# A change to a kernel

A Trainium2 kernel in Tile. Each change is traced through the code before it is run; then its result is given, and at the end why.

## The inputs

From the reference program:

~~~python
D_MODEL = 1024
BATCH = 1
SEQ = 2048
DEPTH = 2
CHUNK = 64
N_EVEN = (DEPTH + 1) // 2
N_ODD = DEPTH // 2
A_WIDTH = D_MODEL // 2
A_HEAD_DIM = 128
A_HEADS = A_WIDTH // A_HEAD_DIM
A_SUB = 8
A_NSUB = CHUNK // A_SUB
B_WIDTH = D_MODEL // 2
B_HEAD_DIM = 64
B_HEADS = B_WIDTH // B_HEAD_DIM
B_DECAY_LORA = 64
B_ICL_LORA = 64
B_VRES_LORA = 32
C_WIDTH = D_MODEL
C_BLOCKS = 4
C_BLOCK_DIM = C_WIDTH // C_BLOCKS
C_CONV = 4
C_POW = 8.0
EVEN_SPLITS = (A_WIDTH, 2 * A_WIDTH, 3 * A_WIDTH, 4 * A_WIDTH, 4 * A_WIDTH + B_WIDTH, 4 * A_WIDTH + 2 * B_WIDTH, 4 * A_WIDTH + 3 * B_WIDTH, 4 * A_WIDTH + 4 * B_WIDTH)
EVEN_COLS = 4 * A_WIDTH + 5 * B_WIDTH
ODD_COLS = 2 * C_WIDTH
DEEPNORM_ALPHA = (2.0 * DEPTH) ** 0.25
DEEPNORM_BETA = (8.0 * DEPTH) ** -0.25
LN_EPS = 1e-5
RMS_EPS = 1e-6
B_GN_EPS = B_HEAD_DIM * 1e-5
kernel_name = 'hybrid_hgrn2_rwkv7_rglru_deepnorm_encoder'
_first_inputs = setup_inputs
_narrow_inputs = setup_inputs
~~~

The reference program's inputs, by name, type and shape:

~~~text
x: float32 [1, 2048, 1024]
c: float32 [1, 1024]
ada_w: float32 [2, 1024, 3072]
ada_b: float32 [2, 3072]
ln_g: float32 [2, 1024]
ln_b: float32 [2, 1024]
ev_w_in: float32 [1, 1024, 4608]
ev_w_out: float32 [1, 1024, 1024]
a_lb_logits: float32 [1, 512]
a_norm_g: float32 [1, 512]
b_mu: float32 [1, 5, 512]
b_w0: float32 [1, 512]
b_w1: float32 [1, 512, 64]
b_w2: float32 [1, 64, 512]
b_a0: float32 [1, 512]
b_a1: float32 [1, 512, 64]
b_a2: float32 [1, 64, 512]
b_kk: float32 [1, 512]
b_ka: float32 [1, 512]
b_rk: float32 [1, 8, 64]
b_gn_g: float32 [1, 512]
b_gn_b: float32 [1, 512]
b_vmu: float32 [0, 512]
b_v0: float32 [0, 512]
b_v1: float32 [0, 512, 32]
b_v2: float32 [0, 32, 512]
od_w_in: float32 [1, 1024, 2048]
od_conv_w: float32 [1, 4, 1024]
od_conv_b: float32 [1, 1024]
od_wa: float32 [1, 4, 256, 256]
od_ba: float32 [1, 4, 256]
od_wx: float32 [1, 4, 256, 256]
od_bx: float32 [1, 4, 256]
od_lam: float32 [1, 1024]
od_w_out: float32 [1, 1024, 1024]
~~~

## The kernel

This version passes the check below. Parts that the changes do not touch are left out, as marked.

~~~python
import math
from contextlib import ExitStack, contextmanager
import numpy as np
import concourse.bacc as bacc
import concourse.bass as bass
import concourse.tile as tile
from concourse import mybir
from concourse.bass_utils import run_bass_kernel_spmd
from concourse.masks import make_identity
from concourse._compat import with_exitstack
F32 = mybir.dt.float32
F32R = mybir.dt.float32r
BF16 = mybir.dt.bfloat16
U8 = mybir.dt.uint8
AF = mybir.ActivationFunctionType
ALU = mybir.AluOpType
AX = mybir.AxisListType
PSUM = bass.MemoryType.PSUM
DRAM = bass.MemoryType.DRAM
P = 128
D = 1024
KT = 8
BLK = 512
SBT = 1024
LEVELS = (32, 16, 8, 4, 2, 1)
ALPHA = math.sqrt(2.0)
DECAY_C = math.exp(-0.5)
INV_STEPS = 6
LN_EXP = "natural_log_exp_and_others"
VEC_FIELDS = (
    ("c", 8),
    ("adb0", 16),
    ("adb1", 16),
    ("a_norm_g", 4),
    ("mu", 20),
    ("w0", 4),
    ("a0", 4),
    ("kk", 4),
    ("ka", 4),
    ("rk", 4),
    ("gn_g", 4),
    ("gn_b", 4),
    ("conv_w", 32),
    ("conv_b", 8),
    ("ba", 8),
    ("bx", 8),
    ("lam", 8),
)
VOFF = {}
_o = 0
for _n, _w in VEC_FIELDS:
    VOFF[_n] = _o
    _o += _w
NVEC = _o
WO0 = (
    (1, "b_kk", 1), (1, "b_m1", 1), (1, "b_ep", 1), (3, "b_bk", 1), (1, "a_b", 1), (1, "a_e", 1), (1, "a_lf", 1),
    (1, "a_kz", 1), (2, "b_zg", 1), (2, "b_bkt", 1), (2, "b_sv", 2),
)
DBG = {}
@with_exitstack
def tile_encoder(
    ctx: ExitStack,
    tc: tile.TileContext,
    xT: bass.AP,
    x: bass.AP,
    vecs: bass.AP,
    ada_w: bass.AP,
    ada_bg: bass.AP,
    ln_g: bass.AP,
    ln_b: bass.AP,
    w_ev: bass.AP,
    w_evo: bass.AP,
    w_zT: bass.AP,
    w1a1: bass.AP,
    w2a2: bass.AP,
    w_od: bass.AP,
    w_gate: bass.AP,
    w_odo: bass.AP,
    out: bass.AP,
):
    nc = tc.nc
    NT = x.shape[0]
    NSB = NT // SBT
    def dbg(name, ap):
        if name in DBG:
            nc.sync.dma_start(DBG[name], ap)
    dram = ctx.enter_context(tc.tile_pool(name="dram", bufs=1, space=DRAM))
    cst = ctx.enter_context(tc.tile_pool(name="cst", bufs=1))
    hp = ctx.enter_context(tc.tile_pool(name="hp", bufs=1))
    wp = ctx.enter_context(tc.tile_pool(name="wp", bufs=4))
    up = ctx.enter_context(tc.tile_pool(name="up", bufs=11))
    sp_ = ctx.enter_context(tc.tile_pool(name="sp", bufs=1))
    pool = [None]
    @contextmanager
    def phase(name):
        before = pool[0]
        with tc.tile_pool(name=name, bufs=1) as p:
            pool[0] = p
            yield
        pool[0] = before
    class _Cur:
        def tile(self, *a, **k):
            return pool[0].tile(*a, **k)
    tp = _Cur()
    ps = ctx.enter_context(tc.tile_pool(name="ps", bufs=1, space=PSUM))
    o_dr = [dram.tile([KT, P, NT], F32, name=f"o_dr{l}") for l in range(2)]
    m_dr = [dram.tile([KT, P, NT], F32, name=f"m_dr{l}") for l in range(2)]
    x1_dr = dram.tile([NT, D], F32, name="x1_dr")
    wf_dr = dram.tile([2, P, KT, P], F32, name="wf_dr")
    gate_dr = [dram.tile([1, D], F32, name=f"gate_dr{l}") for l in range(2)]
    const_phase = phase("start")
    const_phase.__enter__()
    ident = cst.tile([P, P], F32, name="ident")
    make_identity(nc, ident)
    ones = cst.tile([P, 1], F32, name="ones")
    nc.vector.memset(ones, 1.0)
    bones = cst.tile([P, P], F32, name="bones")
    nc.vector.memset(bones, 1.0)
    ones_r = cst.tile([P, P], F32R, name="ones_r")
    nc.vector.tensor_copy(ones_r, bones)
    nc.vector.memset(bones[0:64, 64:128], 0.0)
    nc.vector.memset(bones[64:128, 0:64], 0.0)
    cen = cst.tile([P, P], F32, name="cen")
    nc.vector.scalar_tensor_tensor(out=cen, in0=bones, scalar=-1.0 / 64.0, in1=ident, op0=ALU.mult, op1=ALU.add)
    ident2 = cst.tile([P, 64], F32, name="ident2")
    for i in range(2):
        nc.vector.tensor_copy(ident2[64 * i : 64 * i + 64], ident[64 * i : 64 * i + 64, 64 * i : 64 * i + 64])
    vec = cst.tile([P, NVEC], F32, name="vec")
    nc.sync.dma_start(vec, vecs)
    def V(name, i):
        o = VOFF[name] + i
        return vec[:, o : o + 1]
    def VV(name, n):
        o = VOFF[name]
        return vec[:, o : o + n]
    cond = cst.tile([P, KT], F32, name="cond")
    nc.scalar.activation(cond, VV("c", KT), AF.Silu)
    md = [cst.tile([P, 16], F32, name=f"md{l}") for l in range(2)]
    sh = [m[:, 0:8] for m in md]
    sc1 = [m[:, 8:16] for m in md]
    def mod_add(acc, w, k, first):
        if first:
            nc.vector.tensor_scalar_mul(acc, w, cond[:, k : k + 1])
        else:
            nc.vector.scalar_tensor_tensor(
                out=acc, in0=w, scalar=cond[:, k : k + 1], in1=acc, op0=ALU.mult, op1=ALU.add
            )
    def mod_bias(l, j, pm):
        js = slice(4 * j, 4 * j + 4)
        o = VOFF[f"adb{l}"] + 4 * j
        nc.vector.scalar_tensor_tensor(
            out=md[l][:, js], in0=pm, scalar=0.0 if j < 2 else 1.0, in1=vec[:, o : o + 4], op0=ALU.add, op1=ALU.add
        )
    def mod_cols(l, j, acc, wtile):
        for k in range(KT):
            w = wtile(j, k)
            nc.sync.dma_start(w, ada_w[l, k * P : (k + 1) * P, j * BLK : (j + 1) * BLK])
            mod_add(acc, w, k, first=k == 0)
    def mod_vec(l, j, acc):
        pm = ps.tile([P, 4], F32, name=f"pm{l}_{j}", tag="ta")
        for i in range(4):
            nc.tensor.matmul(pm[:, i : i + 1], acc[:, i * P : (i + 1) * P], ones, start=True, stop=True)
        mod_bias(l, j, pm)
    def mod_gate(l, n, acc):
        pg = ps.tile([P, BLK], F32, name=f"pg{l}_{n}", tag="ta")
        nc.tensor.matmul(pg[0:1], ones, acc, start=True, stop=True)
        gr = up.tile([P, BLK + 3], F32, name=f"gr{l}_{n}", tag="u")[0:1, 0:BLK]
        nc.sync.dma_start(gr, ada_bg[l][:, n * BLK : (n + 1) * BLK])
        nc.vector.scalar_tensor_tensor(out=gr, in0=pg[0:1], scalar=1.0, in1=gr, op0=ALU.add, op1=ALU.add)
        nc.sync.dma_start(gate_dr[l][:, n * BLK : (n + 1) * BLK], gr)
    def mod_start(j):
        acc = [tp.tile([P, BLK], F32, name=f"acc0_{j}_{i}", tag=f"acc{i}", bufs=2) for i in range(2)]
        for k in range(KT):
            w = tp.tile([P, BLK], F32, name=f"adw0_{j}_{k}", tag="adw", bufs=20)
# ... lines 175 to 185 left out
    def x_tile(sb, b, k):
        src = up.tile([P, BLK + 3], F32, name=f"xt{sb}_{b}_{k}", tag="u")[:, 0:BLK]
        t0 = sb * SBT + b * BLK
        nc.sync.dma_start(src, xT[k, :, t0 : t0 + BLK])
        return src
    zw = [tp.tile([P, D], F32, name=f"zw{ct}") for ct in range(4)]
    lw = tp.tile([P, 4, 2, P], F32, name="lw")
# ... lines 193 to 198 left out
    wf = tp.tile([P, 2, KT, P], F32, name="wf")
    for k in range(KT):
        pf = ps.tile([P, 2, P], F32, name=f"pf{k}", tag="mm", bufs=2)
# ... lines 202 to 215 left out
    def late_modulation_steps(l, js):
        wt = ("a_e", "a_lf", "a_w", "a_w")
        for i, j in enumerate(js):
            acc = tp.tile([P, BLK], F32, name=f"acc{l}_{j}", tag=("a_b", "a_kz")[i % 2])
            def wtile(j, k):
                t = wt[k % 4]
                return tp.tile([P, BLK], F32, name=f"adw{l}_{j}_{k}", tag=t, bufs=2 if t == "a_w" else 1)
# ... lines 223 to 228 left out
    smask = cst.tile([P, BLK], BF16, name="smask")
    nc.vector.memset(smask, 1.0)
    nc.vector.memset(smask.rearrange("p (c t) -> p c t", t=64)[:, :, 0:1], 0.0)
    eps_ln = cst.tile([P, 1], F32, name="eps_ln")
    nc.vector.memset(eps_ln, 1e-5)
    eps_rms = cst.tile([P, 1], F32, name="eps_rms")
    nc.vector.memset(eps_rms, 1e-6)
    eps_gn = cst.tile([P, 1], F32, name="eps_gn")
    nc.vector.memset(eps_gn, 64e-5)
    kk_bias = cst.tile([P, 1], F32, name="kk_bias")
    nc.vector.memset(kk_bias, 8.5 * math.log(2.0))
    omu = cst.tile([P, 12], F32, name="omu")
    nc.vector.tensor_scalar(out=omu, in0=VV("mu", 12), scalar1=-1.0, scalar2=1.0, op0=ALU.mult, op1=ALU.add)
    oka = cst.tile([P, 4], F32, name="oka")
    nc.vector.tensor_scalar(out=oka, in0=VV("ka", 4), scalar1=-1.0, scalar2=1.0, op0=ALU.mult, op1=ALU.add)
    bmask = cst.tile([P, P], BF16, name="bmask")
    lmask = cst.tile([P, 6, 32], U8, name="lmask")
    dmask = cst.tile([P, P], U8, name="dmask")
    cv = cst.tile([P, 8], F32, name="cv")
    def mixer_constants():
        tmp = up.tile([P, BLK + 3], F32, name="tmp", tag="u")
# ... lines 250 to 263 left out
        for li, h in enumerate(LEVELS):
# ... lines 265 to 275 left out
            for hf in range(2):
                rows = slice(64 * hf, 64 * hf + 64)
                nc.vector.tensor_copy(lmask[rows, li], mf[rows, 32 * hf : 32 * hf + 32])
        lam = VV("lam", 8)
        nc.scalar.activation(sp[:, 0], lam, AF.Abs)
        nc.scalar.activation(sp[:, 0], sp[:, 0], AF.Exp, scale=-1.0)
        nc.vector.tensor_scalar_add(sp[:, 1], sp[:, 0], 2.0)
# ... lines 283 to 289 left out
        nc.vector.tensor_mul(sp[:, 3], sp[:, 3], sp[:, 0])
        nc.vector.tensor_scalar(out=sp[:, 4], in0=lam, scalar1=-1.0, scalar2=0.0, op0=ALU.mult, op1=ALU.max)
        nc.vector.scalar_tensor_tensor(out=sp[:, 4], in0=sp[:, 3], scalar=2.0, in1=sp[:, 4], op0=ALU.mult, op1=ALU.add)
        nc.vector.tensor_scalar_mul(cv, sp[:, 4], -8.0)
    def ln_exp_after(ins):
        with tc.issue_after(ins.ins), tc.high_priority():
            nc.scalar.preload_act_table_set(LN_EXP)
    def exact_ln(out, in_, after, **kw):
        with tc.high_priority():
            load = nc.scalar.preload_act_table_set("natural_log")
            tc.add_manual_dep(
                load.ins, after.ins.name,
                mybir.DependencyInfo(mybir.DependencyClass.Sync, mybir.DependencyReason.DATA), reason="exact_ln",
            )
            with tc.issue_after(load.ins):
                ln = nc.scalar.activation(out, in_, AF.Ln, **kw)
        ln_exp_after(ln)
    def split(hi, lo, src, eng=None, hi_eng=None):
        (hi_eng or nc.scalar.copy)(hi, src)
        return (eng or nc.vector).tensor_tensor(out=lo, in0=src, in1=hi.bitcast(F32), op=ALU.subtract)
    def h_tiles(key):
        hi = [[hp.tile([P, BLK], F32R, name=f"hh_{key}_{b}_{k}", tag=f"hh{b}{k}") for k in range(KT)] for b in range(2)]
        lo = [[hp.tile([P, BLK], F32R, name=f"hl_{key}_{b}_{k}", tag=f"hl{b}{k}") for k in range(KT)] for b in range(2)]
        return hi, lo
    def prep_h(l, sb, b, k, xt):
        t0 = sb * SBT + b * BLK
        h = tp.tile([P, BLK], F32, name=f"h{l}_{sb}_{b}_{k}", tag=f"h{b}{k}")
# ... lines 317 to 319 left out
        else:
            if k == 0:
                for j in range(4):
                    xt[j] = tp.tile([P, D], F32, name=f"x1_{sb}_{b}_{j}", tag="x1", bufs=6)
                    nc.sync.dma_start(xt[j], x1_dr[t0 + j * P : t0 + (j + 1) * P, :])
            src = ps.tile([P, BLK], F32, name=f"xp{sb}_{b}_{k}", tag=("oa", "yb")[k % 2])
# ... lines 326 to 329 left out
    def make_h(l, sb, pre):
        hi, lo = h_tiles(f"h{l}_{sb}")
        order = [(b, k) for b in range(2) for k in range(KT)]
        if pre is None:
            order.sort(key=lambda o: o[1] // 4)
        for b, k in order:
            if pre is None:
# ... lines 337 to 341 left out
        if pre is None:
            with tc.issue_after(last.ins):
                mixer_constants()
        return hi, lo
    def load_w(src, name, nk=KT, raws=None, ahead=0):
        with tc.high_priority(offset=ahead):
            return split_w(src, name, nk, raws)
    def split_w(src, name, nk, raws):
        wh, wl = [], []
        for i in range(2):
            n = min(4, nk - 4 * i)
            if raws is None:
                raw = wp.tile([P, 4, P], F32, name=f"raw_{name}_{i}", tag="raw", bufs=2)[:, 0:n]
# ... lines 355 to 357 left out
            hi = wp.tile([P, 4, P], F32R, name=f"wh_{name}_{i}", tag="wh")
            lo = wp.tile([P, 4, P], F32R, name=f"wl_{name}_{i}", tag="wl")
# ... lines 360 to 363 left out
    def mm3(pt, ah, al, bh, bl, first, last):
        nc.tensor.matmul(pt, ah, bl, start=first, stop=False)
        nc.tensor.matmul(pt, ah, bh, start=False, stop=False)
        nc.tensor.matmul(pt, al, bh, start=False, stop=last)
    def proj_steps(src, name, hs, evac, w=None, ahead=0):
        wh, wl = w or load_w(src, name, ahead=ahead)
        for b in range(2):
            yield from half_steps(wh, wl, name, hs, b, evac)
    def half_steps(wh, wl, name, hs, b, evac):
        pt = ps.tile([P, BLK], F32, name=f"pp_{name}_{b}", tag="mm", bufs=2)
        for k in range(KT):
            mm3(pt, wh[k], wl[k], hs[0][b][k], hs[1][b][k], k == 0, k == KT - 1)
            if k in (1, 3, 5):
                yield
        evac(b, pt)
        yield
    def proj(*a, **k):
        for _ in proj_steps(*a, **k):
            pass
    def proj_start_steps(ws, hs):
        pts = {}
        for half in range(2):
            for i, (name, (wh, wl), evac) in enumerate(ws):
                for b in range(2):
                    if half == 0:
                        pts[i, b] = ps.tile([P, BLK], F32, name=f"pp_{name}_{b}", tag=("mm", "tb")[i], bufs=2)
# ... lines 390 to 396 left out
    def out_weights(l, sb, w_out, tiles):
        plan = dict(raw={}, wo=([[], []], [[], []]))
        def fetch():
            plan["gb"] = [up.tile([P, BLK + 3], F32, name=f"gb{l}_{sb}_{n}", tag="u")[:, 0:BLK] for n in range(2)]
            todo = [(n, k) for n in range(2) for k in range(KT)]
            for t in tiles():
                for i in range(t.shape[1]):
                    n, k = todo.pop(0)
                    plan["raw"][n, k] = t[:, i]
                    nc.sync.dma_start(t[:, i], w_out[k, :, n * BLK : (n + 1) * BLK])
            for n in range(2):
                nc.sync.dma_start(
                    plan["gb"][n], gate_dr[l][:, n * BLK : (n + 1) * BLK].broadcast_to([P, BLK])
                )
        def half(n):
            for k in range(KT):
                hi, lo = (
                    hp.tile([P, BLK], F32R, name=f"h{c}_wo{l}_{sb}_{n}_{k}", tag=f"h{c}{n}{k}") for c in "hl"
                )
                plan["wo"][0][n].append(hi)
                plan["wo"][1][n].append(lo)
                split(
                    hi, lo, plan["raw"][n, k],
                    nc.gpsimd if n and k in (1, 4) else None,
                    nc.vector.tensor_copy if n and k in (3, 6) else None,
                )
        plan.update(fetch=fetch, half=half)
        return plan
    def out_proj(l, sb, plan, src_x, dst, tail, after):
        wo, gb = plan["wo"], plan["gb"]
        rs, ws = {}, {}
        def load(j):
            t0 = sb * SBT + j * P
            nm = f"{l}_{sb}_{j}"
            rs[j] = tp.tile([P, D], F32, name=f"r_{nm}", tag="r", bufs=3)
            nc.sync.dma_start(rs[j], src_x[t0 : t0 + P, :])
            mh, ml = load_w(m_dr[l][0 : KT - 1, :, t0 : t0 + P].rearrange("k p t -> p k t"), f"mx_{nm}", KT - 1, ahead=100)
            tj = slice(j % 4 * P, (j % 4 + 1) * P)
            mh.append(tail[j // 4][0][:, tj])
            ml.append(tail[j // 4][1][:, tj])
            ws[j] = mh, ml
        def half(j, n):
# ... lines 439 to 441 left out
            pt = ps.tile([P, BLK], F32, name=f"po_{nm}_{n}", tag="mm", bufs=2)
# ... lines 443 to 445 left out
            y = tp.tile([P, BLK], F32, name=f"y_{nm}_{n}", tag="y", bufs=2)
# ... lines 447 to 450 left out
        def norm(j):
# ... lines 452 to 454 left out
            st = tp.tile([P, 2, 6], F32, name=f"st_{nm}", tag="st", bufs=2)
            for n in range(2):
                nc.vector.bn_stats(out=st[:, n], in_=r[:, n * BLK : (n + 1) * BLK])
            mv = tp.tile([P, 4], F32, name=f"mv_{nm}", tag="mv", bufs=2)
# ... lines 459 to 474 left out
        lg = tp.tile([P, D], F32, name=f"lg{l}_{sb}", tag="lg")
        nc.sync.dma_start(lg, ln_g[l].broadcast_to([P, D]))
        lb = tp.tile([P, D], F32, name=f"lb{l}_{sb}", tag="lb")
# ... lines 478 to 485 left out
    def gate_steps(l, sb, hs, wsrc, ct0, order, tail, plan):
        def half(name, dt=F32):
            return up.tile([P, BLK + 3], dt, name=f"{name}_{l}_{sb}", tag="u")[:, 0:BLK]
        t0 = sb * SBT
        def tile_evac(n, k, whole):
            go, oi = {}, {}
            def silu_mul(bs):
                for b in bs:
                    silu = nc.scalar.activation(go[b], go[b], AF.Silu)
                if l == 0:
                    ln_exp_after(silu)
                for b in bs:
                    nc.vector.tensor_mul(go[b], go[b], oi[b])
            def evac(b, pt):
                if b == 0 and l == 0:
                    g2 = tp.tile([P, 2, BLK], F32, name=f"go_{l}_{sb}_{k}", tag=("lr", "sgi")[n % 2])
                    go.update({0: g2[:, 0], 1: g2[:, 1]})
                if l:
                    go[b] = half(f"go{k}_{b}")
                nc.scalar.copy(go[b], pt)
                bs = (range(2) if b else ()) if whole else (b,)
                for j in bs:
                    oi[j] = half(f"oi{k}_{j}")
                    nc.sync.dma_start(oi[j], o_dr[l][k, :, t0 + j * BLK : t0 + (j + 1) * BLK])
                if len(bs):
                    silu_mul(bs)
                if k == order[-1]:
                    hl = [half(f"m{i}_{b}", F32R) for i in range(2)]
                    split(hl[0], hl[1], go[b])
                    tail.append(hl)
                else:
                    for j in bs:
                        nc.sync.dma_start(m_dr[l][k, :, t0 + j * BLK : t0 + (j + 1) * BLK], go[j])
            return evac
        for n, k in enumerate(order[:-2]):
            yield from proj_steps(wsrc[ct0(k)], f"g{l}_{sb}_{k}", hs, tile_evac(n, k, True), ahead=100 * l)
        ws = [load_w(wsrc[ct0(k)], f"g{l}_{sb}_{k}", ahead=100 * l) for k in order[-2:]]
        evacs = [tile_evac(KT - 2 + i, k, False) for i, k in enumerate(order[-2:])]
        plan["fetch"]()
        for b in range(2):
            for i in range(2):
                yield from half_steps(*ws[i], f"g{l}_{sb}_{order[KT - 2 + i]}", hs, b, evacs[i])
            plan["half"](b)
    a_state = [None] * 4
    st_tiles = []
    for i in range(1):
        t = cst.tile([P, BLK], F32, name=f"st_{i}")
        nc.gpsimd.memset(t, 0.0)
        st_tiles.append(t)
    def a_steps(hh, sb, b, us):
        q, z, iv = (us[i][b][:, 0:BLK] for i in range(3))
        nm = f"a{hh}_{sb}_{b}"
        def t2k(tag, bufs=1, dt=F32):
            return tp.tile([P, BLK], dt, name=f"{tag}_{nm}", tag=tag, bufs=bufs)
        e = t2k("a_e")
        nc.scalar.activation(e, z, AF.Abs)
        nc.scalar.activation(e, e, AF.Exp, scale=-1.0)
        nc.scalar.activation(e, e, AF.Ln, bias=1.0)
        lf = t2k("a_lf")
        nc.vector.scalar_tensor_tensor(out=lf, in0=z, scalar=0.0, in1=e, op0=ALU.min, op1=ALU.subtract)
        bb = t2k("a_b")
        nc.vector.tensor_tensor_scan(out=bb, data0=smask, data1=lf, initial=0.0, op0=ALU.mult, op1=ALU.add)
        kz = t2k("a_kz")
        nc.vector.tensor_sub(kz, lf, z)
        kf = t2k("a_e")
        nc.scalar.activation(kf, kz, AF.Exp)
        nc.vector.tensor_sub(kz, kz, bb)
        st = st_tiles[0]
        v128 = lambda t: t.rearrange("p (j two t) -> p j two t", two=2, t=64)
        half = lambda t, h: t.rearrange("p (n two h) -> p n two h", two=2, h=h)
        def decays(li):
            h = LEVELS[li]
            w = tp.tile([P, BLK], F32, name=f"w{li}_{nm}", tag="a_w", bufs=2)
            if h == 1:
                nc.scalar.activation(w, lf, AF.Exp)
            else:
                mid = half(bb, h)[:, :, 0, h - 1 : h].broadcast_to([P, BLK // (2 * h), h])
                nc.vector.tensor_add(half(w, h)[:, :, 0], half(kz, h)[:, :, 0], mid)
                nc.vector.tensor_sub(half(w, h)[:, :, 1], half(bb, h)[:, :, 1], mid)
                nc.scalar.activation(w, w, AF.Exp)
            nc.vector.tensor_mul(half(w, h)[:, :, 1], half(w, h)[:, :, 1], half(q, h)[:, :, 1])
            return kf if h == 1 else w, w
        def scores(lis, ws):
            sc = ps.tile([P, 2, 4, 32], F32, name=f"sc{lis[0]}_{nm}", tag="oa")
# ... lines 570 to 593 left out
        pv = ps.tile([P, BLK], F32, name=f"pv_{nm}", tag="ta")
        for j in range(4):
            nc.tensor.transpose(pv[:, j * P : (j + 1) * P], iv[:, j * P : (j + 1) * P], ident)
        scores((5, 0), (w_5, w_0))
        vt = t2k("a_lf")
        nc.scalar.copy(vt, pv)
        ws = decays(1), decays(2)
        yield 4
        scores((1, 2), ws)
        sc = ps.tile([P, BLK], F32, name=f"scd_{nm}", tag="ta")
# ... lines 604 to 610 left out
        ws = decays(3), decays(4)
        v64 = lambda t: t.rearrange("p (c t) -> p c t", t=64)
        ke = kz
        nc.vector.tensor_add(v64(ke), v64(kz), v64(bb)[:, :, 63:64].broadcast_to([P, 8, 64]))
# ... lines 615 to 621 left out
        s6 = ps.tile([64, 4, 64], F32, name=f"s6_{nm}", tag="ta")
        for j in range(4):
            nc.tensor.matmul(s6[:, j], v128(ke)[:, j, 0], v128(qe)[:, j, 1], start=True, stop=True)
        nc.scalar.copy(v128(st)[0:64, :, 1], s6)
        end = lambda i: v128(eb)[:, :, i, 63:64]
        nc.vector.tensor_mul(v128(ke)[:, :, 0], v128(ke)[:, :, 0], end(1).broadcast_to([P, 4, 64]))
        nc.vector.tensor_mul(v128(qe)[:, :, 1], v128(qe)[:, :, 1], end(0).broadcast_to([P, 4, 64]))
        dec = tp.tile([P, 4, 1], F32, name=f"dec_{nm}", tag="a_dec")
        nc.vector.tensor_mul(dec, end(0), end(1))
        yield 2
        pk = ps.tile([P, BLK], F32, name=f"pk_{nm}", tag="ta")
# ... lines 633 to 637 left out
        pst = ps.tile([P, BLK], F32, name=f"pst_{nm}", tag="ta")
        for j in range(4):
            js = slice(j * P, (j + 1) * P)
            nc.tensor.matmul(pst[:, js], kt[:, js], vt[:, js], start=True, stop=True)
        sx = t2k("a_e")
        s_in = a_state[hh]
        s_out = a_state[hh] = s_in or sp_.tile([P, P], F32, name=f"s_{nm}", tag=f"a_s{hh}")
        states = [s_in] + [sx[:, j * P : (j + 1) * P] for j in range(3)] + [s_out]
        def state_after(j):
            js = slice(j * P, (j + 1) * P)
            if states[j] is None:
                nc.vector.tensor_copy(states[j + 1], pst[:, js])
            else:
                nc.vector.scalar_tensor_tensor(
                    out=states[j + 1], in0=states[j], scalar=dec[:, j], in1=pst[:, js], op0=ALU.mult, op1=ALU.add
                )
        for j in range(3):
            state_after(j)
        yield 2
        po = ps.tile([P, BLK], F32, name=f"po_{nm}", tag="oa")
        for j in range(4):
            js = slice(j * P, (j + 1) * P)
            nc.tensor.matmul(po[:, js], vt[:, js], st[:, js], start=True, stop=states[j] is None)
            if states[j] is not None:
                nc.tensor.matmul(po[:, js], states[j], qe[:, js], start=False, stop=True)
        state_after(3)
        sq = t2k("a_e")
        nc.scalar.activation(sq, po, AF.Square)
        hi = t2k("a_kz", dt=F32R)
        nc.scalar.activation(hi, po, AF.Square)
        lo = t2k("a_b", dt=F32R)
        nc.vector.tensor_tensor(out=lo, in0=sq, in1=hi.bitcast(F32), op=ALU.subtract)
        yield 2
        pss = ps.tile([P, BLK], F32, name=f"pss_{nm}", tag="ta")
        nc.tensor.matmul(pss, ones_r, hi, start=True, stop=False)
        nc.tensor.matmul(pss, ones_r, lo, start=False, stop=True)
        rs = t2k("a_lf")
        nc.scalar.activation(rs, pss, AF.Ln, scale=1.0 / 128.0, bias=eps_rms)
        nc.scalar.activation(rs, rs, AF.Exp, scale=-0.5)
        o = t2k("a_kz")
        nc.vector.scalar_tensor_tensor(out=o, in0=po, scalar=V("a_norm_g", hh), in1=rs, op0=ALU.mult, op1=ALU.mult)
        t0 = sb * SBT + b * BLK
# ... lines 680 to 682 left out
    for i in range(2):
        t = cst.tile([P, 8, 64], F32, name=f"tt_{i}")
        nc.gpsimd.memset(t, 0.0)
        tt_tiles.append(t)
    tt_count = [0]
    xd = cst.tile([P, 8, 32], F32, name="xd")
    nc.gpsimd.memset(xd, 0.0)
    def rate_steps(p, sb, b, lr, sgi_of):
        sgi = sgi_of[p, b] = tp.tile([P, 2, BLK], F32, name=f"sgi_{p}_{sb}_{b}", tag="sgi")
        w2a2_sb = tp.tile([P, P], F32, name=f"w2a2_{p}_{sb}_{b}", tag="w2a2")
        nc.sync.dma_start(w2a2_sb, w2a2[:, p * P : (p + 1) * P])
        yield 2
        ls = slice(b * BLK, (b + 1) * BLK)
        pws = [ps.tile([P, BLK], F32, name=f"pw_{p}_{sb}_{i}_{b}", tag="tb", bufs=2) for i in range(2)]
        for i in range(2):
            rows = slice(64 * i, 64 * i + 64)
            nc.tensor.matmul(pws[i], w2a2_sb[rows], lr[rows, ls], start=True, stop=True)
        for i, bias in enumerate(("w0", "a0")):
            last = nc.scalar.activation(sgi[:, i], pws[i], AF.Sigmoid, bias=V(bias, p))
        ln_exp_after(last)
    def evac_lerp(key, i, p, dst):
        ct = (0, 16 + 4 * i + p)
        def evac(b, pt):
            u = up.tile([P, BLK + 3], F32, name=f"u_{key}_{b}", tag="u")[:, 0:BLK]
            mu = V("mu", 4 * i + p)
            nc.scalar.activation(u, pt, AF.Identity, scale=omu[:, 4 * i + p : 4 * i + p + 1])
            with tc.high_priority(offset=500):
                nc.vector.scalar_tensor_tensor(
                    out=u[:, 1:BLK], in0=pt[:, 0 : BLK - 1], scalar=mu, in1=u[:, 1:BLK], op0=ALU.mult, op1=ALU.add
# ... lines 712 to 716 left out
            cr = sp_.tile([P, 1], F32, name=f"cr_{key}_{b}", tag=f"cr{ct[1]}", bufs=2)
# ... lines 718 to 721 left out
    def b_steps(p, sb, b, us, sgi_of):
# ... lines 723 to 725 left out
        def t2k(tag, bufs=1, dt=F32):
            return tp.tile([P, BLK], dt, name=f"{tag}_{nm}", tag=tag, bufs=bufs)
        v64 = lambda t: t.rearrange("p (c t) -> p c t", t=64)
        ls = slice(b * BLK, (b + 1) * BLK)
        sg = sgi[:, 0]
        icl = sgi[:, 1]
        kkr = t2k("b_kk")
        ep = tp.tile([P, 8, 65], F32, name=f"ep_{nm}", tag="b_ep")
        sq = ep.rearrange("p c t -> p (c t)")[:, 0:BLK]
# ... lines 735 to 737 left out
        pss = ps.tile([P, BLK], F32, name=f"pss_{nm}", tag="tb", bufs=2)
        nc.tensor.matmul(pss, bones, sq, start=True, stop=True)
        m = t2k("b_m1")
        mx = nc.vector.tensor_scalar_max(m, pss, 1e-24)
        exact_ln(m, m, mx, scale=131072.0)
# ... lines 743 to 747 left out
        nc.scalar.activation(ep[:, :, 1:65], v64(cs), AF.Exp, scale=-DECAY_C)
        em = t2k("b_m1")
        nc.scalar.activation(em, cs, AF.Exp, scale=DECAY_C)
        lam = tp.tile([P, 8], F32, name=f"lam_{nm}", tag="b_lam", bufs=2)
        nc.gpsimd.tensor_copy(lam, ep[:, :, 64])
        zr = tp.tile([P, 8, 2, 64], F32, name=f"zr_{nm}", tag="b_zr", bufs=2)
        nc.vector.scalar_tensor_tensor(
# ... lines 755 to 757 left out
        bk = tp.tile([P, 8, 3, 64], F32, name=f"bk_{nm}", tag="b_bk")
# ... lines 759 to 766 left out
        sc = tp.tile([P, 2, 8, P], F32, name=f"zb_{nm}", tag="b_sc", bufs=2)
        msk = bmask.rearrange("p (o c) -> p o c", o=1).broadcast_to([P, 4, P])
        for c4 in range(2):
            yield (6, 2)[c4]
            pscs = [ps.tile([P, 4, P], F32, name=f"psc_{nm}_{hd}_{c4}", tag="tb", bufs=2) for hd in range(2)]
# ... lines 772 to 783 left out
        ad = dram.tile([8, 8, 16, 16], F32, name=f"ad_{nm}", tag="ad", bufs=2)
# ... lines 785 to 787 left out
        ai = tp.tile([P, 16, 16], F32, name=f"ai_{nm}", tag="b_ai")
# ... lines 789 to 791 left out
        pbn = ps.tile([P, BLK], F32, name=f"pbn_{nm}", tag="tb", bufs=2)
        nc.tensor.matmul(pbn, bones, icl, start=True, stop=True)
        sv = tp.tile([P, 8, 2, 64], F32, name=f"sv_{nm}", tag="b_sv", bufs=2)
        pv = ps.tile([P, 8, 64], F32, name=f"pv_{nm}", tag="tb", bufs=2)
# ... lines 796 to 801 left out
        nc.vector.tensor_mul(bv, v, pbn)
        yield 2
        bkt = tp.tile([P, 2, 8, 64], F32, name=f"bkt_{nm}", tag="b_bkt")
        for hd in range(2):
            hs = slice(64 * hd, 64 * hd + 64)
            pk = ps.tile([P, 8, 64], F32, name=f"pk_{nm}_{hd}", tag="tb", bufs=2)
            for c in range(8):
                nc.tensor.transpose(pk[:, c], bk[hs, c, hd : hd + 2].rearrange("p a s -> p (a s)"), ident[hs, hs])
            nc.scalar.copy(bkt[:, hd], pk)
        yield 2
        hds = ((0, slice(0, 64)), (1, slice(64, 128)))
        zg = tp.tile([P, 8, 2, 64], F32, name=f"zg_{nm}", tag="b_zg")
        pzt = ps.tile([P, 8, 64], F32, name=f"pzt_{nm}", tag="tb", bufs=2)
        pg = ps.tile([P, 8, 64], F32, name=f"pg_{nm}", tag="tb", bufs=2)
        for c in range(8):
            for hd, hs in hds:
                nc.tensor.matmul(pzt[hs, c], zr[hs, c, 0], ident[hs, hs], start=True, stop=True)
        for c in range(8):
            for hd, hs in hds:
                ks = slice(64 - 64 * hd, 128 - 64 * hd)
                nc.tensor.matmul(pg[hs, c], sc[ks, hd, c, 0:64], sv[ks, c, hd], start=True, stop=True)
        nc.scalar.copy(zg[:, :, 0], pzt)
        nc.scalar.copy(zg[:, :, 1], pg)
        xt = tp.tile([P, 8, 16], F32, name=f"xt_{nm}", tag="b_xt")
        pr = tp.tile([P, 8 * 16], F32, name=f"pr_{nm}", tag="b_pr")
        nc.gpsimd.memset(ai.rearrange("p s t -> p (s t)")[:, 0:256:17], 1.0)
        nc.gpsimd.memset(xt, 0.0)
        for q in range(2):
            nc.gpsimd.memset(xt.rearrange("p n i -> p (n i)")[64 * q : 64 * q + 64, q:128:18], 1.0)
        for i in range(1, 16):
            n = i // 2 + 1
            pv_ = pr[:, 0 : n * (i + 1)].rearrange("p (n j) -> p n j", j=i + 1)
            av = ai[:, 0 : i + 1, i].rearrange("p (o j) -> p o j", o=1).broadcast_to([P, n, i + 1])
            nc.vector.tensor_mul(pv_, xt[:, 0:n, 0 : i + 1], av)
            nc.vector.tensor_reduce(out=xt[:, 0:n, i], in_=pv_, axis=AX.X, op=ALU.add)
        xd_dr = dram.tile([8, 8, 8, 2, 16], F32, name=f"xd_{nm}", tag="xd", bufs=2)
        for q in range(2):
            nc.sync.dma_start(xd_dr[:, :, :, q].rearrange("kb c n j -> (kb c) n j"), xt[64 * q : 64 * q + 64])
        for kb in range(8):
            o_ = 16 * (kb % 2)
            nc.sync.dma_start(
                xd[16 * kb : 16 * kb + 16, :, o_ : o_ + 16], xd_dr[kb].rearrange("c n q j -> (n q) c j")
            )
        xn = tp.tile([P, 8, 32], F32, name=f"xn_{nm}", tag="b_xn")
        nc.vector.transpose(xn, xd)
        x32 = tp.tile([P, 8, 32], F32, name=f"x32_{nm}", tag="b_ai")
        nc.gpsimd.tensor_copy(x32, xd)
        yield INV_STEPS
        plq = ps.tile([P, 8, 16], F32, name=f"plq_{nm}", tag="tb", bufs=2)
        for c in range(8):
            for hb in range(4):
                rb = slice(32 * hb, 32 * hb + 32)
                o_ = 32 * (hb % 2)
                nc.tensor.matmul(
                    plq[rb, c], sc[rb, hb // 2, c, o_ : o_ + 32], xn[rb, c, 0:16], start=True, stop=True
                )
        lq = tp.tile([P, 8, 16], F32, name=f"lq_{nm}", tag="b_pr")
        nc.scalar.copy(lq, plq)
        yield 2
        pzq = ps.tile([P, 8, 16], F32, name=f"pzq_{nm}", tag="tb", bufs=2)
        for c in range(8):
            for hb in range(4):
                rb = slice(32 * hb, 32 * hb + 32)
                nc.tensor.matmul(
                    pzq[32 * hb : 32 * hb + 16, c], lq[rb, c], xd[rb, c, 16:32], start=True, stop=True
                )
        for hb in range(4):
            nc.scalar.copy(x32[32 * hb : 32 * hb + 16, :, 16:32], pzq[32 * hb : 32 * hb + 16])
        xn = tp.tile([P, 8, 32], F32, name=f"xm_{nm}", tag="b_xn")
        nc.vector.transpose(xn, x32)
        tt = tt_tiles[tt_count[0] % 2]
        tt_count[0] += 1
        for hb in range(4):
            rs_ = slice(32 * hb, 32 * hb + 32)
            o_ = 32 * (hb % 2)
            nc.gpsimd.tensor_copy(tt[rs_, :, o_ : o_ + 32], x32[rs_])
        yield 2
        plx = ps.tile([P, 8, 32], F32, name=f"plx_{nm}", tag="tb", bufs=2)
        for c in range(8):
            for hd in range(2):
                r0 = slice(64 * hd, 64 * hd + 32)
                r1 = slice(64 * hd + 32, 64 * hd + 64)
                nc.tensor.matmul(plx[r1, c], sc[r0, hd, c, 32:64], xn[r0, c], start=True, stop=True)
        lx = tp.tile([P, 8, 32], F32, name=f"lx_{nm}", tag="b_xn")
        for hd in range(2):
            r1 = slice(64 * hd + 32, 64 * hd + 64)
            nc.scalar.copy(lx[r1], plx[r1])
        yield 2
        pz = ps.tile([P, 8, 32], F32, name=f"pz_{nm}", tag="tb", bufs=2)
        for c in range(8):
            for hd in range(2):
                r0 = slice(64 * hd, 64 * hd + 32)
                r1 = slice(64 * hd + 32, 64 * hd + 64)
                nc.tensor.matmul(pz[r0, c], lx[r1, c], x32[r1, c], start=True, stop=True)
        for hd in range(2):
            r0 = slice(64 * hd, 64 * hd + 32)
            nc.scalar.copy(tt[r0, :, 32:64], pz[r0])
        wt = tp.tile([P, 8, 64], F32, name=f"wt_{nm}", tag="b_wt")
        yield 2
        for c4 in range(2):
            cs4 = slice(4 * c4, 4 * c4 + 4)
            pw = ps.tile([P, 4, 2, 64], F32, name=f"pwv_{nm}_{c4}", tag=("yb", "cg")[c4])
            for ci in range(4):
                c = 4 * c4 + ci
                for hd, hs in hds:
                    nc.tensor.matmul(
# ... lines 908 to 914 left out
        for c4 in range(2):
            cs4 = slice(4 * c4, 4 * c4 + 4)
            pm = ps.tile([P, 4, 2, 64], F32, name=f"pmq_{nm}_{c4}", tag=("yb", "cg")[c4])
            for ci in range(4):
                c = 4 * c4 + ci
                for hd, hs in hds:
                    nc.tensor.matmul(pm[hs, ci, 0], wt[hs, c], bkt[hs, hd, c], start=True, stop=True)
                for hd, hs in hds:
                    nc.tensor.matmul(pm[hs, ci, 1], wt[hs, c], sc[hs, hd, c, 64:128], start=True, stop=True)
            nc.vector.tensor_add(
                sc[:, 0, cs4, 0:64], pm[:, :, 0], ident2.rearrange("p (o j) -> p o j", o=1).broadcast_to([P, 4, 64])
            )
            nc.vector.tensor_add(sc[:, 1, cs4, 0:64], pm[:, :, 1], zr[:, cs4, 1])
        yield 2
        st = tp.tile([P, 7, 64], F32, name=f"sb_{nm}", tag="b_st")
        pn = ps.tile([P, 8, 64], F32, name=f"pn_{nm}", tag="cg")
        for c in range(8):
            for hd, hs in hds:
                nc.tensor.matmul(
                    pn[hs, c], bkt[:, hd, c], sv[:, c, hd], start=c == 0, stop=True, skip_group_check=True
                )
        s_new = sp_.tile([P, 64], F32, name=f"s_{nm}", tag=f"b_s{p}", bufs=2)
        states = [b_state[p]] + [st[:, c] for c in range(7)] + [s_new]
        b_state[p] = s_new
        for c in range(8):
            if states[c] is not None:
                for hd, hs in hds:
                    nc.tensor.matmul(
                        pn[hs, c], sc[hs, 0, c, 0:64], states[c][hs], start=False, stop=True, skip_group_check=True
                    )
            nc.vector.tensor_scalar_mul(states[c + 1], pn[:, c], lam[:, c : c + 1])
            yield 1
        py = ps.tile([P, 8, 64], F32, name=f"py_{nm}", tag="yb")
        for c in range(8):
            for hd, hs in hds:
                nc.tensor.matmul(
                    py[hs, c], sv[:, c, hd], sc[:, hd, c, 64:128], start=c == 0, stop=True, skip_group_check=True
                )
        for c in range(8):
            if states[c] is not None:
                for hd, hs in hds:
                    nc.tensor.matmul(
                        py[hs, c], states[c][hs], sc[hs, 1, c, 0:64], start=False, stop=True, skip_group_check=True
                    )
        zf = sc.rearrange("p h c t -> p (h c t)")
        yp = py.rearrange("p c t -> p (c t)")
        sq = zf[:, 0:BLK]
        nc.scalar.activation(sq, yp, AF.Square)
        yield 2
        pvr = ps.tile([P, BLK], F32, name=f"pvr_{nm}", tag="cg")
        nc.tensor.matmul(pvr, bones, sq, start=True, stop=True)
        rs = zf[:, BLK : 2 * BLK]
        nc.scalar.activation(rs, pvr, AF.Ln, scale=1.0 / 64.0, bias=eps_gn)
        nc.scalar.activation(rs, rs, AF.Exp, scale=-0.5)
        y = zf[:, 2 * BLK : 3 * BLK]
        nc.vector.scalar_tensor_tensor(out=y, in0=yp, scalar=V("gn_g", p), in1=rs, op0=ALU.mult, op1=ALU.mult)
        nc.vector.scalar_tensor_tensor(out=y, in0=y, scalar=V("gn_b", p), in1=bv, op0=ALU.add, op1=ALU.add)
        t0 = sb * SBT + b * BLK
        nc.sync.dma_start(o_dr[0][4 + p, :, t0 : t0 + BLK], y)
    c_state = [None] * 8
    def mix_c(g, sb, us):
        wh, wl = load_w(w_gate[g], f"wg{sb}_{g}", ahead=100)
        nm = f"c{g}_{sb}"
        xc = tp.tile([P, 2, SBT], F32, name=f"xc_{nm}", tag="c_x")
        gr = tp.tile([P, 2, SBT], F32, name=f"gr_{nm}", tag="c_gr")
        gi = tp.tile([P, 2, SBT], F32, name=f"gi_{nm}", tag="c_gi")
        for b in range(2):
# ... lines 982 to 984 left out
            for i in range(2):
# ... lines 986 to 996 left out
                hi = tp.tile([P, BLK], F32R, name=f"xh{i}_{nm}_{b}", tag=f"c_h{i}", bufs=2)
                lo = tp.tile([P, BLK], F32R, name=f"xl{i}_{nm}_{b}", tag=f"c_l{i}", bufs=2)
                split(hi, lo, x_)
                xh.append(hi)
                xl.append(lo)
            for i in range(2):
                ct = 2 * g + i
                for gt, t in enumerate((gr, gi)):
                    pt = ps.tile([P, BLK], F32, name=f"pg_{nm}_{b}_{i}_{gt}", tag="tb", bufs=2)
# ... lines 1006 to 1012 left out
        th = tp.tile([P, 2, SBT], F32, name=f"th_{nm}", tag="c_th")
# ... lines 1014 to 1019 left out
        for i in range(2):
            ct = 2 * g + i
            h = tp.tile([P, SBT], F32, name=f"hc{i}_{nm}", tag="c_o", bufs=2)
# ... lines 1023 to 1026 left out
            cs = sp_.tile([P, 1], F32, name=f"cs{i}_{nm}", tag=f"c_s{ct}", bufs=2)
# ... lines 1028 to 1031 left out
    def evac_u(key, ct, nshift, dst):
        def evac(b, pt):
            u = up.tile([P, BLK + 3], F32, name=f"u_{key}_{b}", tag="u")
            nc.scalar.copy(u[:, nshift : nshift + BLK], pt)
            if nshift:
                prev = carry.get(ct)
                if prev is None:
                    nc.gpsimd.memset(u[:, 0:nshift], 0.0)
                else:
                    nc.gpsimd.tensor_copy(u[:, 0:nshift], prev)
                cr = sp_.tile([P, nshift], F32, name=f"cr_{key}_{b}", tag=f"cr{nshift}_{ct[1]}", bufs=2)
                nc.gpsimd.tensor_copy(cr, u[:, BLK : BLK + nshift])
                carry[ct] = cr
            dst[b] = u
        return evac
    def low_rank(sb, hs, lr, w_first):
        l2 = [None, None]
        def evac_shift(b, pt):
            l2[b] = up.tile([P, BLK + 3], F32, name=f"l2_{sb}_{b}", tag="u")[:, 0 : BLK + 1]
            nc.scalar.copy(l2[b][:, 1 : BLK + 1], pt)
            if "lora" not in carry:
                nc.gpsimd.memset(l2[b][:, 0:1], 0.0)
            else:
                nc.gpsimd.tensor_copy(l2[b][:, 0:1], carry["lora"])
            lc = sp_.tile([P, 1], F32, name=f"lc_{sb}_{b}", tag="lc", bufs=2)
            nc.gpsimd.tensor_copy(lc, l2[b][:, BLK : BLK + 1])
            carry["lora"] = lc
        def evac(b, pt):
            lrb = lr[:, b * BLK : (b + 1) * BLK]
            nc.vector.tensor_sub(lrb, pt, l2[b][:, 1 : BLK + 1])
            nc.vector.tensor_add(lrb, lrb, l2[b][:, 0:BLK])
            nc.scalar.activation(lrb[0:64], lrb[0:64], AF.Tanh)
        if sb == 0:
            yield from proj_start_steps(((f"z{sb}_1", w_first[0], evac_shift), (f"z{sb}_0", w_first[1], evac)), hs)
        else:
            yield from proj_steps(wf_dr[1], f"z{sb}_1", hs, evac_shift, w_first[0])
            yield from proj_steps(wf_dr[0], f"z{sb}_0", hs, evac)
    def mix0(sb, hs, w_first):
        lr = tp.tile([P, SBT], F32, name=f"lr{sb}", tag="lr")
        sgi_of, tail = {}, []
        plan = out_weights(0, sb, w_evo, lambda: [
            tp.tile([P, n, BLK], F32, name=f"wo0_{sb}_{i}", tag=tag, bufs=bufs)
            for i, (n, tag, bufs) in enumerate(WO0)
        ])
        ub = [[[None, None] for _ in range(3)] for _ in range(4)]
        ua = [[[None, None] for _ in range(3)] for _ in range(4)]
        def projections():
            yield from low_rank(sb, hs, lr, w_first)
            for g in range(4):
                for i in range(3):
                    key = f"b{sb}_{i}_{g}"
                    yield from proj_steps(w_ev[16 + 4 * i + g], key, hs, evac_lerp(key, i, g, ub[g][i]))
                for i in (1, 2, 0):
                    ct = 4 * i + g
                    key = f"a{sb}_{ct}"
                    yield from proj_steps(w_ev[ct], key, hs, evac_u(key, (0, ct), 0, ua[g][i]))
            yield from gate_steps(
                0, sb, hs, w_ev, lambda k: 12 + k if k < 4 else 28 + k, (0, 1, 2, 4, 5, 6, 3, 7), tail, plan
            )
        tasks = []
        if sb == 0:
            tasks.append((18, late_modulation_steps(0, (4, 5))))
        if sb == NSB - 1:
            tasks.append((18 if NSB > 1 else 36, late_modulation_steps(1, range(6))))
        for g in range(4):
            for b in range(2):
                early = 4 if g == 3 and b else 0
                tasks.append((34 + 48 * g + 24 * b - early, rate_steps(g, sb, b, lr, sgi_of)))
                tasks.append((40 + 48 * g + 24 * b - early, (g, b, b_steps, ub)))
                tasks.append((64 + 48 * g + 24 * b, (g, b, a_steps, ua)))
        tasks = [[at, task] for at, task in tasks]
        steps = projections()
        now = 0
        with tc.manual_schedule(engines={nc.tensor.engine}):
            while tasks or steps is not None:
                if steps is not None and next(steps, "end") == "end":
                    steps = None
                now += 1
                for entry in list(tasks):
                    if entry[0] > now:
                        continue
                    if isinstance(entry[1], tuple):
                        g, b, make, us = entry[1]
                        entry[1] = make(g, sb, b, us[g], sgi_of) if make is b_steps else make(g, sb, b, us[g])
                    wait = next(entry[1], None)
                    if wait is None:
                        tasks.remove(entry)
                    else:
                        entry[0] = now + wait
        return tail, plan
    def mix1(sb, hs, w_first):
        for g in range(4):
            us = [[None, None] for _ in range(2)]
            for i in range(2):
                ct = 2 * g + i
                proj(
                    w_od[ct], f"c{sb}_{ct}", hs, evac_u(f"c{sb}_{ct}", (1, ct), 3, us[i]),
                    w_first[0] if ct == 0 else None, ahead=100,
                )
            mix_c(g, sb, us)
        tail = []
        plan = out_weights(1, sb, w_odo, lambda: [
            tp.tile([P, 4, BLK], F32, name=f"wo1_{sb}_{tag}", tag=tag) for tag in ("c_x", "c_gr", "c_gi", "c_th")
        ])
        for _ in gate_steps(1, sb, hs, w_od, lambda k: 8 + k, range(KT), tail, plan):
            pass
        return tail, plan
    pre, pre_phase = None, const_phase
    order = [(l, sb) for l in range(2) for sb in range(NSB)]
    for i, (l, sb) in enumerate(order):
# ... lines 1142 to 1147 left out
        hs = make_h(l, sb, pre)
# ... lines 1149 to 1151 left out
        pre_phase.__exit__(None, None, None)
        with phase(f"mix{l}_{sb}"):
            tail, wo = (mix0, mix1)[l](sb, hs, w_first)
        pre, pre_phase = {}, phase(f"pre{i}")
        pre_phase.__enter__()
        xt = [None] * 4
        def after(j):
            if i + 1 < len(order):
                tp_out, pool[0] = pool[0], pre_pool
                for n in range(16) if NSB == 1 and j == 7 else () if NSB == 1 else (2 * j, 2 * j + 1):
                    b, k = n // KT, n % KT
                    pre[b, k] = prep_h(*order[i + 1], b, k, xt)
                pool[0] = tp_out
        pre_pool = pool[0]
        with phase(f"out{l}_{sb}"):
            out_proj(l, sb, wo, x1_dr if l else x, out if l else x1_dr, tail, after)
    pre_phase.__exit__(None, None, None)
def lay_out(i):
    f = np.ascontiguousarray
    cols = lambda v, n: np.asarray(v).reshape(n, P).T
    vecs = np.concatenate(
        [
# ... lines 1174 to 1179 left out
            cols(i["b_a0"][0], 4),
            cols(i["b_kk"][0], 4),
            cols(i["b_ka"][0], 4),
            cols(i["b_rk"][0], 4),
# ... lines 1184 to 1192 left out
    )
    tiles = lambda w: f(w.reshape(KT, P, -1, P).transpose(2, 1, 0, 3))
    nt = i["x"].shape[1]
    gates = np.stack([i["od_wa"][0], i["od_wx"][0]], axis=1)
    gates = gates.reshape(4, 2, 2, P, 2, P).transpose(0, 3, 1, 2, 4, 5).reshape(4, P, 8, P)
    return dict(
# ... lines 1199 to 1204 left out
        ln_b=f(i["ln_b"][:, None]),
        w_ev=tiles(i["ev_w_in"][0]),
        w_evo=f(i["ev_w_out"][0].reshape(KT, P, D)),
        w_zT=f(i["ev_w_in"][0][:, 28 * P : 32 * P].T.reshape(4, P, D)),
# ... lines 1209 to 1214 left out
def kernel(**inputs):
    arrays = lay_out({k: np.asarray(v) for k, v in inputs.items()})
    nc = bacc.Bacc("TRN2", target_bir_lowering=False, num_devices=1, dynamic_dma_scratch_size=1024)
    aps = [
        nc.dram_tensor(f"in_{n}_dram", a.shape, mybir.dt.from_np(a.dtype), kind="ExternalInput").ap()
# ... lines 1220 to 1222 left out
    out = nc.dram_tensor("out_0_dram", (nt, D), F32, kind="ExternalOutput").ap()
    with tile.TileContext(nc) as tc:
        tile_encoder(tc, *aps, out)
    r = run_bass_kernel_spmd(nc, [{f"in_{n}_dram": a for n, a in arrays.items()}], core_ids=[0])
    return r.results[0]["out_0_dram"].reshape(1, nt, D)
~~~

## The check

Each version is built for the chip and then run in the instruction-level simulator with its race detector on. The run must end, and the outputs must be finite and agree with the reference within bounds. A version can fail by a data race, a semaphore race, a deadlock, NaN or inf, wrong values, a read of memory that it has not written, or a refusal by the build. The simulator fills memory that was never written with NaN and refuses most reads of bytes that still belong to an earlier tile. Tile gives a tile its slot at its first write; tiles of one tag take their slots in the order in which the code first writes them, while other ready work may be reordered; a deadlock over slots is found when the kernel is built.

## Change 1, to the kernel above

~~~diff
--- before.py
+++ after.py
@@ -53,8 +53,8 @@
     _o += _w
 NVEC = _o
 WO0 = (
-    (1, "b_kk", 1), (1, "b_m1", 1), (1, "b_ep", 1), (3, "b_bk", 1), (1, "a_b", 1), (1, "a_e", 1), (1, "a_lf", 1),
-    (1, "a_kz", 1), (2, "b_zg", 1), (2, "b_bkt", 1), (2, "b_sv", 2),
+    (1, "b_kk", 1), (1, "b_m1", 1), (1, "b_ep", 1), (3, "b_bk", 1), (2, "b_zg", 1), (2, "b_bkt", 1),
+    (2, "b_sv", 2), (2, "b_sv", 2), (1, "b_bv", 2), (1, "b_bv", 2),
 )
 DBG = {}
 @with_exitstack
@@ -88,7 +88,7 @@
     cst = ctx.enter_context(tc.tile_pool(name="cst", bufs=1))
     hp = ctx.enter_context(tc.tile_pool(name="hp", bufs=1))
     wp = ctx.enter_context(tc.tile_pool(name="wp", bufs=4))
-    up = ctx.enter_context(tc.tile_pool(name="up", bufs=11))
+    up = ctx.enter_context(tc.tile_pool(name="up", bufs=15))
     sp_ = ctx.enter_context(tc.tile_pool(name="sp", bufs=1))
     pool = [None]
     @contextmanager
@@ -828,12 +828,15 @@
         nc.gpsimd.memset(xt, 0.0)
         for q in range(2):
             nc.gpsimd.memset(xt.rearrange("p n i -> p (n i)")[64 * q : 64 * q + 64, q:128:18], 1.0)
+        yield 1
         for i in range(1, 16):
             n = i // 2 + 1
             pv_ = pr[:, 0 : n * (i + 1)].rearrange("p (n j) -> p n j", j=i + 1)
             av = ai[:, 0 : i + 1, i].rearrange("p (o j) -> p o j", o=1).broadcast_to([P, n, i + 1])
             nc.vector.tensor_mul(pv_, xt[:, 0:n, 0 : i + 1], av)
             nc.vector.tensor_reduce(out=xt[:, 0:n, i], in_=pv_, axis=AX.X, op=ALU.add)
+            if i == 9:
+                yield 1
         xd_dr = dram.tile([8, 8, 8, 2, 16], F32, name=f"xd_{nm}", tag="xd", bufs=2)
         for q in range(2):
             nc.sync.dma_start(xd_dr[:, :, :, q].rearrange("kb c n j -> (kb c) n j"), xt[64 * q : 64 * q + 64])
@@ -846,7 +849,7 @@
         nc.vector.transpose(xn, xd)
         x32 = tp.tile([P, 8, 32], F32, name=f"x32_{nm}", tag="b_ai")
         nc.gpsimd.tensor_copy(x32, xd)
-        yield INV_STEPS
+        yield INV_STEPS - 2
         plq = ps.tile([P, 8, 16], F32, name=f"plq_{nm}", tag="tb", bufs=2)
         for c in range(8):
             for hb in range(4):
@@ -868,14 +871,15 @@
         for hb in range(4):
             nc.scalar.copy(x32[32 * hb : 32 * hb + 16, :, 16:32], pzq[32 * hb : 32 * hb + 16])
         xn = tp.tile([P, 8, 32], F32, name=f"xm_{nm}", tag="b_xn")
-        nc.vector.transpose(xn, x32)
+        with tc.high_priority(offset=300):
+            nc.vector.transpose(xn, x32)
         tt = tt_tiles[tt_count[0] % 2]
         tt_count[0] += 1
         for hb in range(4):
             rs_ = slice(32 * hb, 32 * hb + 32)
             o_ = 32 * (hb % 2)
             nc.gpsimd.tensor_copy(tt[rs_, :, o_ : o_ + 32], x32[rs_])
-        yield 2
+        yield 4
         plx = ps.tile([P, 8, 32], F32, name=f"plx_{nm}", tag="tb", bufs=2)
         for c in range(8):
             for hd in range(2):
@@ -942,7 +946,8 @@
                     nc.tensor.matmul(
                         pn[hs, c], sc[hs, 0, c, 0:64], states[c][hs], start=False, stop=True, skip_group_check=True
                     )
-            nc.vector.tensor_scalar_mul(states[c + 1], pn[:, c], lam[:, c : c + 1])
+            with tc.high_priority(offset=300):
+                nc.vector.tensor_scalar_mul(states[c + 1], pn[:, c], lam[:, c : c + 1])
             yield 1
         py = ps.tile([P, 8, 64], F32, name=f"py_{nm}", tag="yb")
         for c in range(8):
@@ -1086,7 +1091,7 @@
                     key = f"a{sb}_{ct}"
                     yield from proj_steps(w_ev[ct], key, hs, evac_u(key, (0, ct), 0, ua[g][i]))
             yield from gate_steps(
-                0, sb, hs, w_ev, lambda k: 12 + k if k < 4 else 28 + k, (0, 1, 2, 4, 5, 6, 3, 7), tail, plan
+                0, sb, hs, w_ev, lambda k: 12 + k if k < 4 else 28 + k, (0, 1, 2, 4, 5, 6, 7, 3), tail, plan
             )
         tasks = []
         if sb == 0:
@@ -1098,7 +1103,7 @@
                 early = 4 if g == 3 and b else 0
                 tasks.append((34 + 48 * g + 24 * b - early, rate_steps(g, sb, b, lr, sgi_of)))
                 tasks.append((40 + 48 * g + 24 * b - early, (g, b, b_steps, ub)))
-                tasks.append((64 + 48 * g + 24 * b, (g, b, a_steps, ua)))
+                tasks.append((76 + 48 * g + 24 * b, (g, b, a_steps, ua)))
         tasks = [[at, task] for at, task in tasks]
         steps = projections()
         now = 0
~~~

### Trace

1. The diff in order.
 - `WO0`: the four `a_*` entries go; a second `(2, "b_sv", 2)` and two `(1, "b_bv", 2)` come in.
 - Pool `up` goes from 11 to 15 slots of tag `u`.
 - `b_steps`: `yield 1` before the `for i in range(1, 16)` loop, `yield 1` inside it at `i == 9`, `INV_STEPS - 2`, a raised priority on the second `nc.vector.transpose(xn, x32)`, `yield 4` instead of 2 before `plx`, a raised priority on the state update.
 - `gate_steps` call of layer 0: order ends `7, 3` instead of `3, 7`.
 - `a_steps` tasks start at 76 + 48g + 24b instead of 64.

2. `WO0`. Does the list still hold 16 slices for the 16 (n, k) pairs of `todo`? 1+1+1+3+2+2 = 10, then 2+2+1+1 = 6, so 16; `todo.pop(0)` empties exactly. Are all of them live together? Two `b_sv` tiles on two slots and two `b_bv` tiles on two slots are. A `b_sv` slot is `[P, 8, 2, 64]`, 1024 elements, equal to `[P, 2, BLK]`. The line that allocates `bv` is left out, so its tag and `bufs` are not visible. The tiles are written only by DMA and read by `split`, so nothing on the tensor queue waits for them before `out_proj`.

3. `up`, bufs 15. Each slot is 515 × 4 = 2060 bytes, so growth is about 8 KiB per partition. The pool total cannot be formed, because several tiles are in lines left out. No finding here.

4. Slots of tag `u` under the later `a_steps`. Taking 16 steps for `low_rank`, group g writes its projections from step 16 + 48g, two tiles every 8 steps. `ua[g]` is written at 44, 48, 52, 56, 60, 64 (+48g). The readers now start at 76 and 100. Around step 108 (+48g) the live tiles are 3 of `ua[g]` b=1, 3 of `ub[g+1]` b=1, 3 of `ua[g+1]` b=0 and 2 of b=1, which makes 11, or 14 if `ub[g+1]` b=0 still lingers. With 15 slots the evacuation finds a slot, so `mm` banks do not stall on a reader that stands later on the tensor queue. Four more slots answer the longer hold.

5. The new yields in `b_steps`. `pr`, `xt`, `ai` keep their single slots across the new yields; is anything of another instance between them? The instances are 24 steps apart, 20 for (3,0) to (3,1). From the `b_bkt` transposes at step T the visible yields give 2, 1, 1, 4, 2, 4, 2, 2, 2, so `pn` comes at T+20, or later if the left-out lines 908 to 914 yield. The next `b_bkt` for (3,1) comes at T+20, and (3,0) stands earlier in `tasks`, so its `pn` is traced first at equal `now`. If it were 2 later, only the two `tb` banks of `pk` would be waiting, and `pzt` of (3,1) at T+22 again follows `pn` of (3,0). The circle does not form on either count.

6. Priority on the transpose and on `tensor_scalar_mul(states[c + 1], ...)`. Both remain ordinary traced instructions: `xn` depends on `x32`, whose quarter writes by `nc.scalar.copy` precede it, and `states[c + 1]` depends on `pn`. Priority moves ready work only. Operands are unchanged. This closes on the dependency, not on the timing.

7. The order of reads of `o_dr`. Are the producers traced before `oi` is loaded? Gate projections start at 208; the six whole ones end at 256. The last two evacuate at 260 (k=7, b=0), 264 (k=3, b=0), 268 (k=7, b=1), 272 (k=3, b=1). `a_steps(3, ., 1)` starts at 76+144+24 = 244, leaving 27 steps; its visible yields add up to 10 and others are left out. `b_steps(3, ., 1)` starts at 204; visible yields are 6+2+2+2+1+1+4+2+4+2+2+2+8+2 = 40 against 63 available. Moving k=3 last therefore suits the delayed `a_steps`. The left-out yields keep this from being fully proven, but nothing printed contradicts it.

8. What else depends on the order's last element? In `evac`:
 `if k == order[-1]: hl = [half(f"m{i}_{b}", F32R) ...]; split(hl[0], hl[1], go[b]); tail.append(hl)`
 `else: ... nc.sync.dma_start(m_dr[l][k, :, ...], go[j])`.
 Before the change order[-1] was 7: k = 0..6 went to `m_dr[0]` and k = 7 stayed on chip as `tail`. After it, order[-1] is 3: `m_dr[0]` receives k = 0, 1, 2, 4, 5, 6, 7, and k = 3 becomes `tail`. The diff has no hunk in `out_proj`.

9. Does `out_proj` follow the order by some other route? `load(j)` is printed:
 `load_w(m_dr[l][0 : KT - 1, :, t0 : t0 + P].rearrange("k p t -> p k t"), ..., KT - 1, ahead=100)`, then `mh.append(tail[j // 4][0][:, tj])`.
 Slices 0..6 are read, a fixed range, and `tail` is appended as the eighth. `plan` carries only `raw`, `wo`, `gb`, `fetch`, `half`; no order travels in it. First trip, l=0, sb=0, j=0: k = 0..6, t = 0..127. Slice k=3 is among them.

10. Who writes `m_dr[0][3]`? The tiles are `dram.tile([KT, P, NT], F32, name=f"m_dr{l}")`, one per layer in a pool of one buffer. The only printed writer is the `else` branch of step 8, which k=3 no longer takes: in half b=0 and in half b=1 alike `k == order[-1]` holds. Could an earlier superblock have filled it? sb=0 is the first use, and sb=1 covers other columns and also skips k=3. So `m_dr[0][3, :, 0:2048]` is never written, and the simulator holds NaN there. Nothing waits for it either: a DMA with no writer to depend on simply proceeds, so the run does not hang at this point.

11. Where the bytes go. The DMA puts k = 0..3 of the raw tile into SBUF; `split_w` (body partly left out) makes `hi` and `lo` from it as the stationary operands `mh[3]`, `ml[3]`. A NaN enters every token's row of the product for all 512 columns of both halves, then the residual `r`, `bn_stats`, `x1_dr` and the second layer. Independently, `m_dr[0][7]` is written and never read, and `tail`, now head 3 of the a part, takes position 7, while `half(n)` fetches weights as `w_out[k]` in plain order k = 0..7. The mispairing alone would give wrong finite values, but the NaN covers it.

12. Layer 1 for comparison: `gate_steps(1, sb, hs, w_od, ..., range(KT), ...)` still ends with 7, and `m_dr[1][0:7]` is fully written. The fault is confined to layer 0, whose output feeds layer 1 through `x1_dr`.

13. Weighing. Steps 2, 3, 5 and 7 leave residual doubts about unseen lines, none certain. Step 10 is certain on every schedule: `out_proj` of layer 0 reads `m_dr[0][3]`, which nobody has written. Since unwritten memory is filled with NaN, and the bytes belong to no earlier tile, the forecast is that NaN shows up in the split and matmul of the first `out_proj`. The same fault could be labelled an unwritten read, which is the second choice; a build refusal for space is a distant third.

Verdict before the run: it produces NaN or inf (chance of passing: 3 in 100).

### Result

The version produced NaN or inf.

~~~text
NonfiniteError: m_dr0_77 has 16384 nan elements, 25%
~~~

## Trying a fix

Step 10 found it. `m_dr0_77` is layer 0's `m_dr`; the 16384 NaN elements are slice k=3, 128 × 128, of the four-slice load, hence 25%. Packing `m_dr` by position and inserting the tail at head 3 supplies both the missing data and the weight pairing.

~~~diff
--- before.py
+++ after.py
@@ -433,6 +433,6 @@
             mh, ml = load_w(m_dr[l][0 : KT - 1, :, t0 : t0 + P].rearrange("k p t -> p k t"), f"mx_{nm}", KT - 1, ahead=100)
             tj = slice(j % 4 * P, (j % 4 + 1) * P)
-            mh.append(tail[j // 4][0][:, tj])
-            ml.append(tail[j // 4][1][:, tj])
+            mh.insert(plan["last"], tail[j // 4][0][:, tj])
+            ml.insert(plan["last"], tail[j // 4][1][:, tj])
             ws[j] = mh, ml
         def half(j, n):
@@ -516,5 +516,5 @@
                 else:
                     for j in bs:
-                        nc.sync.dma_start(m_dr[l][k, :, t0 + j * BLK : t0 + (j + 1) * BLK], go[j])
+                        nc.sync.dma_start(m_dr[l][n, :, t0 + j * BLK : t0 + (j + 1) * BLK], go[j])
             return evac
         for n, k in enumerate(order[:-2]):
@@ -522,4 +522,5 @@
         ws = [load_w(wsrc[ct0(k)], f"g{l}_{sb}_{k}", ahead=100 * l) for k in order[-2:]]
         evacs = [tile_evac(KT - 2 + i, k, False) for i, k in enumerate(order[-2:])]
+        plan["last"] = order[-1]
         plan["fetch"]()
         for b in range(2):
~~~

Positions 0 to 6 now hold heads 0, 1, 2, 4, 5, 6, 7, and inserting head 3 restores natural order beside `w_out[k]`. Layer 1 stays the same. No tile or slot is added. The left-out product lines likely pair `mh[k]` with weight k. A hidden fault could remain if left-out yields carry `a_steps(3, ., 1)` past the `oi` read of head 3 at step 272. That risk appears modest. Chance of passing: 87 in 100.

The patched version passed the check.

The pass bears out both halves of the cause: slice 3 is now written and the finite results agree with the reference, though the patched version was not run on a chip. The patch cures the fault and gives up no part of the change. Inserting at `order[-1]` relies on the other heads ascending. Another place to mend was `fetch`: with `m_dr` packed by position as here and `tail` still appended, it could take the `w_out` rows in the new order. A change to `fetch` alone would leave slice 3 unwritten. The pairing of `mh[k]` with weight k was guessed at left-out lines.

## Why change 1 failed

The rule comes from the code: `gate_steps` picks the on-chip head by `k == order[-1]`, while `out_proj` took slices `0 : KT - 1` and appended `tail` as the eighth operand. The two agree only if the order ends with `KT - 1`. The old ending `3, 7` protected these lines.

A chip would be harmed too (not run): by the code it would use stale DRAM bytes as k = 3 and pair head 3 with the weights of k = 7.

The trace in hindsight. Steps 8 to 10 decided it: the new last element, the fixed slice range, no writer for slice 3.

Step 13 places the first sighting too late: "NaN shows up in the split and matmul of the first `out_proj`". The message names `m_dr0` itself, the source of the load, ahead of both.

Step 11 names the wrong function for the weights: `fetch` loads `w_out[k]`, and `half(n)` only splits the tiles already loaded. Its second fault, the mispairing of `tail`, is real all the same; filling slice 3 alone would have left it, and the insertion in the patched version removes it.

Steps 2, 5 and 7 leaned on left-out lines; step 4 took 16 steps for `low_rank`, which for sb = 0 runs through `proj_start_steps`, partly left out. The patched version keeps every hunk of the change, the order ending `7, 3` included. Its pass settles for the simulator the doubts about `WO0`, 15 slots of `u`, the new yields, the start at 76 and the read of head 3 of `o_dr`.

To carry over. When a change reorders a list whose last element is treated specially, look for every consumer that hard-codes which element that was, here `0 : KT - 1` plus an appended `tail`.
